# A change to a kernel

A Trainium2 kernel in raw Bass. Each change is traced through the code before it is run; then its result is given, and at the end why.

## The inputs

From the reference program:

~~~python
D_MODEL = 2048
BATCH = 1
SEQ = 256
DEPTH = 1
POOL_WINDOWS = (2, 4, 8, 16)
POOL_GROUP = D_MODEL // 8
POOL_WIDTH = POOL_GROUP * len(POOL_WINDOWS)
ATTN_HEADS = 16
ATTN_KV_HEADS = 4
ATTN_HEAD_DIM = 64
ATTN_WINDOW = 128
ATTN_BLOCK = 128
Q_WIDTH = ATTN_HEADS * ATTN_HEAD_DIM
KV_WIDTH = ATTN_KV_HEADS * ATTN_HEAD_DIM
RET_HEADS = 4
RET_KEY_DIM = 256
RET_VALUE_DIM = 512
RET_CHUNK = 128
RQK_WIDTH = RET_HEADS * RET_KEY_DIM
RV_WIDTH = RET_HEADS * RET_VALUE_DIM
FFN_HIDDEN = 5632
RMS_EPS = 1e-6
N_BRANCHES = 3
IN_SPLITS = (POOL_WIDTH, Q_WIDTH, KV_WIDTH, KV_WIDTH, RQK_WIDTH, RQK_WIDTH, RV_WIDTH, RV_WIDTH)
IN_WIDTH = int(sum(IN_SPLITS))
IN_OFFSETS = tuple(int(o) for o in np.cumsum(IN_SPLITS)[:-1])
kernel_name = "hybrid_gated_pool_swa_retention_macaron"
_drawn_inputs = setup_inputs
def setup_inputs(seed: int = 0) -> dict:
    key = jax.random.key(seed)
    ks = jax.random.split(key, 32)
    f32 = jnp.float32
    def dense(k, shape, fan_in):
        return jax.random.normal(k, shape, f32) * (fan_in ** -0.5)
    def gain(k, shape):
        return 1.0 + 0.05 * jax.random.normal(k, shape, f32)
    L, D, F = DEPTH, D_MODEL, FFN_HIDDEN
    return {
        "x": jax.random.normal(ks[0], (BATCH, SEQ, D), f32),
        "ffn1_pre": gain(ks[1], (L, D)),
        "ffn1_up": dense(ks[2], (L, D, 2 * F), D),
        "ffn1_down": dense(ks[3], (L, F, D), F),
        "ffn1_post": gain(ks[4], (L, D)),
        "mix_pre": gain(ks[5], (L, D)),
        "w_in": dense(ks[6], (L, D, IN_WIDTH), D),
        "pool_w": dense(ks[7], (L, len(POOL_WINDOWS), POOL_GROUP, POOL_GROUP), POOL_GROUP),
        "pool_scale": gain(ks[8], (L, POOL_WIDTH)),
        "attn_sinks": jax.random.normal(ks[9], (L, ATTN_HEADS), f32),
        "ret_norm": gain(ks[10], (L, RV_WIDTH)),
        "w_pool_out": dense(ks[11], (L, POOL_WIDTH, D), POOL_WIDTH),
        "w_attn_out": dense(ks[12], (L, Q_WIDTH, D), Q_WIDTH),
        "w_ret_out": dense(ks[13], (L, RV_WIDTH, D), RV_WIDTH),
        "w_gate": dense(ks[14], (L, D, N_BRANCHES * D), D),
        "w_out": dense(ks[15], (L, D, D), D),
        "mix_post": gain(ks[16], (L, D)),
        "ffn2_pre": gain(ks[17], (L, D)),
        "ffn2_up": dense(ks[18], (L, D, 2 * F), D),
        "ffn2_down": dense(ks[19], (L, F, D), F),
        "ffn2_post": gain(ks[20], (L, D)),
    }
def setup_inputs(seed=0):
    import zlib
    import numpy as np
    out = dict(_drawn_inputs(seed))
    spreads = {}
    factors = {'ret_norm': 3.008, 'ffn2_post': 3.634, 'pool_scale': 3.216, 'attn_sinks': 2.86}
    for name, (base, spread) in spreads.items():
        noise = np.random.default_rng([zlib.crc32(name.encode()), seed]).standard_normal(out[name].shape)
        drawn = base * np.exp(spread * noise) if base else spread * noise
        out[name] = __import__('jax').numpy.asarray(drawn.astype(out[name].dtype))
    for name, factor in factors.items():
        out[name] = (out[name] * factor).astype(out[name].dtype)
    return out
~~~

## The kernel

This version passes the check below. Parts that the changes do not touch are left out, as marked.

~~~python
import concourse.bass as bass
from concourse import mybir
from contextlib import ExitStack
P = 128
D = 2048
SEQ = 256
MT = SEQ // P
FFN = 5632
STRIP = 512
CH = D // STRIP
SLOTS = 4
KG = 2
LINE = 512
EPS = 1e-6
POOL_WINDOWS = (2, 4, 8, 16)
PG = 256
HEADS = 16
KVH = 4
QPK = HEADS // KVH
DH = 64
RKD = 256
RVD = 512
OFF_XP, OFF_K, OFF_RQ, OFF_RV, OFF_RG = 0, 2048, 2560, 4608, 6656
KD, KF = D // P, FFN // P
GD = KD // KG
GF = KF // KG
GH = GD // 2
# ... lines 28 to 33 stand in the diff
NST = NUP - 1
S_TILES = 2 * NQUAD
S_K0 = KD - S_TILES
SECTIONS = [("first0", 1, 2 * GD, 2), ("up0", NST, 2 * GD, 2), ("down0", CH // 2, 2 * GF, 2),
            ("kv", 1, GD, 1), ("heads", KVH, 4 * GD, 4), ("merge", CH, 4 * GD + 2 * GH, 6), ("out", CH // 2, 2 * GD, 2),
            ("first1", 1, 2 * GD, 2), ("up1", NST, 2 * GD, 2), ("down1", CH // 2, 2 * GF, 2)]
def section_starts():
    groups, strips, g, s = {}, {}, 0, 0
    for name, iters, ng, ns in SECTIONS:
        groups[name], strips[name] = (g, ng), (s, ns)
        g, s = g + iters * ng, s + iters * ns
    return groups, strips
SQ = 32
SPLIT_PIECES = ("x0", "x1", "x2", "merged", "ret", "pool", "pv1", "pv0")
def bank_uses():
    uses, count = {}, [0, 0, 0, 0]
# ... lines 50 to 61 left out
    def strassen(f):
        use(f"s{f}", 2, 3)
        for _ in range(NST):
# ... lines 65 to 86 left out
def hybrid_trunk(nc, t, out):
# ... lines 88 to 94 left out
    up = [grouped(t["ffn1_up"][0]), grouped(t["ffn2_up"][0])]
# ... lines 96 to 100 left out
    with ctx:
# ... lines 102 to 114 left out
        w_raw = sb("w_raw", [P, SLOTS, KG * STRIP], f32)
        w_hi = sb("w_hi", [P, SLOTS, KG * STRIP], f32r)
        w_lo = sb("w_lo", [P, SLOTS, KG * STRIP], f32r)
# ... lines 118 to 156 left out
        act_raw = sb("act_raw", [P, NUP, P // SQ, MT, 4, SQ], f32, at=r + strip_bytes)
# ... lines 158 to 213 left out
        def sem(name):
            return ctx.enter_context(nc.semaphore(name))
        w_landed = [sem(f"w_landed{s}") for s in range(SLOTS)]
        block1_landed = [sem(f"block1_landed{s}") for s in range(SLOTS)]
        w_rounded = sem("w_rounded")
        w_split = sem("w_split")
# ... lines 220 to 242 left out
        sq_added = sem("sq_added")
        mean_ready = sem("mean_ready")
        rs_ready = sem("rs_ready")
        max_ready = sem("max_ready")
        exp_done = sem("exp_done")
        prob_ready = sem("prob_ready")
        o_squares = sem("o_squares")
        ret_ready = sem("ret_ready")
        k_now_ready = sem("k_now_ready")
        v_rounded = sem("v_rounded")
        inner_rounded = sem("inner_rounded")
        inner_split = sem("inner_split")
        dve_step = sem("dve_step")
        blocks_turned = sem("blocks_turned")
        hid_landed = sem("hid_landed")
        hid_rounded = sem("hid_rounded")
# ... lines 259 to 264 stand in the diff
        h_scaled_ready = sem("h_scaled_ready")
        s_summed = sem("s_summed")
        s_rounded = sem("s_rounded")
        s_split = sem("s_split")
# ... lines 269 to 274 stand in the diff
            assert G0[sec][0] % SLOTS == 0 and G0[sec][1] % SLOTS == 0
            return 16 * (G0[sec][0] // SLOTS + i * (G0[sec][1] // SLOTS) + n // SLOTS + 1)
        def two_blocks(n):
            return n < 2 * GD
        def block_landed(g, n):
            return 16 * (g * (2 * GD // SLOTS) + n // SLOTS + 1)
        def before(i, iters):
            return nc.s_assert_within(i - 1, 0, iters - 2, skip_runtime_bounds_check_because="it stands inside If(i > 0)")
        def pair_of(sec, k):
            return (S0[sec][0] + k) % 2
        def strip_in_pair(sec, i, k):
            return (S0[sec][0] + k) // 2 + i * (S0[sec][1] // 2)
        def use(piece, b, n=0, of=USES):
            u = of[piece, b]
            step = u[1] - u[0] if len(u) > 1 else 0
            assert all(u[j] == u[0] + j * step for j in range(len(u)))
            return u[0] + n * step
        def wait_strip(eng, sec, i, n):
            eng.wait_ge(w_used, group(sec, i, n) + 1 + SLOTS)
        def wait_strip_read(eng, sec, i, k):
            eng.wait_ge(acc_read[pair_of(sec, k)], strip_in_pair(sec, i, k) + 2)
        def wait_filled(eng, piece, b, n=0):
            eng.wait_ge(filled[b], use(piece, b, n) + 1)
        def wait_read(eng, piece, b, n=0):
            eng.wait_ge(read[b], use(piece, b, n) + 2)
        def wait_rounded(eng, piece, b, n=0):
            eng.wait_ge(rounded[b], use(piece, b, n, SPLITS) + 1)
# ... lines 302 to 314 left out
        def turns(f, p):
            return NUP * f + p + 1
        def wait_turned_in(eng, f, p):
            eng.wait_ge(hid_landed, 16 * NQ * NQ * turns(f, p))
        def raw_tile(p, m):
            return act_raw[:, p, :, m, :, :].rearrange("p q k i -> p k q i")
        def act_tile(a, p, m):
            return a[:, 4 * p:4 * p + 4, m * P:(m + 1) * P].rearrange("p k (q i) -> p k q i", i=SQ)
        def quad(f, i, j):
            return NQUAD * (NST * f + i) + j
        QUAD_GATE = {ng: j for j, (ng, nu, k) in enumerate(QUADS)}
        QUAD_UP = {nu: j for j, (ng, nu, k) in enumerate(QUADS)}
        T_SLOT = (1, 0, 1)
        COMBINED = ("u4", "hid")
        def wait_combined(eng, f, i, what):
            eng.wait_ge(combined, len(COMBINED) * (NST * f + i) + COMBINED.index(what) + 1)
        def w_cols(sec, n):
# ... lines 332 to 337 stand in the diff
        DVE_CHUNKS = (CH, CH, CH)
        def wait_h(eng, blk, m, c):
            on_dve = DVE_CHUNKS[blk]
            if c < on_dve:
                eng.wait_ge(h_ready, MT * sum(DVE_CHUNKS[:blk]) + m * on_dve + c + 1)
            else:
                eng.wait_ge(h_ready_pool, MT * sum(CH - d for d in DVE_CHUNKS[:blk]) + m * (CH - on_dve) + c - on_dve + 1)
        MEAN = {"pre0": 0, "post0": 1, "pre1": 3, "o": 4, "post1": 4 + KVH, "pre2": 6 + KVH, "post2": 7 + KVH}
        MEAN_ROW = {"pre0": 0, "post0": 1, "pre1": 2, "o": 3, "post1": 4, "pre2": 5, "post2": 6}
        AHEAD = {"down0": 0, "merge": CH // 2, "out": CH // 2 + CH, "down1": CH + CH}
        SQUARES, at = {}, 0
        for name, sets in (("pre0", 1), ("down0", CH), ("pre1", 1), ("out", CH), ("pre2", 1), ("down1", CH)):
            SQUARES[name], at = at, at + sets * MT
        NCONST = 7
        ctx.enter_context(nc.allow_non_contiguous_dma(reason="a few KB of gains, one element for each partition"))
        block = ctx.enter_context(nc.Block())
        def per_k_tile(v):
            return v.rearrange("(k p) -> p k", p=P)
        def by_k_tile(v):
            return v.rearrange("(k p) -> k p", p=P)
        def wait_last_y(eng, blk, m):
            if m == 0:
                eng.wait_ge(y_ready, (blk + 1) * CH // 2)
            else:
                wait_strip_read(eng, ("down0", "out", "down1")[blk], CH // 2 - 1, 1)
        @block.sync
# ... lines 364 to 369 stand in the diff
                return w_raw[:, s, :].rearrange("p (kk n) -> p kk n", kk=KG)
            def load_two_blocks(sec, i, n, src0, src1):
                s, half = n % SLOTS, STRIP // 2
                sp.wait_ge(w_split, group(sec, i, n) + 1)
                sp.dma_start(slot(s)[:, :, 0:half], src0).then_inc(w_landed[s], 16)
                sp.dma_start(slot(s)[:, :, half:], src1).then_inc(block1_landed[s], 16)
            def up_loads(f):
                for n in range(2 * GD):
                    load(f"first{f}", 0, n, up[f][n % GD][:, :, (n // GD) * FFN:(n // GD) * FFN + STRIP])
                    if f == 0 and n in (0, 1, 3, 4):
                        if n == 0:
                            load_x_cols(0, STRIP // 2, x_first_landed)
                            load_x_cols(STRIP // 2, STRIP, x_landed[0])
                        else:
                            load_x((n + 2) // 2)
                source = {n: (k, 0) for n, k in PLAIN_GATE}
                source.update({n: (k, FFN) for n, k in PLAIN_UP})
                for ng, nu, k in QUADS:
                    source[ng], source[nu] = (k, 0), (k, FFN)
                with sp.Fori(0, NST) as i:
                    for n in range(2 * GD):
                        if n - SLOTS in QUAD_GATE:
                            sp.wait_ge(t_summed, 3 * (quad(f, i, QUAD_GATE[n - SLOTS]) + 1))
                            sp.sem_inc(slot_summed, 1)
                        if n - SLOTS in QUAD_UP:
                            sp.wait_ge(t_summed, 3 * (quad(f, i, QUAD_UP[n - SLOTS]) + 1))
                            sp.sem_inc(slot_summed, 1)
                        k, half = source[n]
# ... lines 398 to 403 stand in the diff
                        load(f"down{f}", i, n, down[f][n % GF][:, :, ds((2 * i + n // GF) * STRIP, STRIP)])
            def load_x_cols(lo, hi, landed):
                cols = slice(lo, hi)
                sp.dma_start(h[:, :, cols], t["x"][0].rearrange("(m p) n -> p m n", p=P)[:, :, cols]).then_inc(landed, 16)
            def load_x(c):
                load_x_cols(c * STRIP, (c + 1) * STRIP, x_landed[c])
            def store(m, c):
                wait_h(sp, 2, m, c)
                sp.dma_start(out[0][m * P:(m + 1) * P, c * STRIP:(c + 1) * STRIP],
                             h[:, m, c * STRIP:(c + 1) * STRIP]).then_inc(out_landed, 16)
            up_loads(0)
            down_loads(0)
            for n in range(GD):
                load("kv", 0, n, w_in[n][:, :, OFF_K:OFF_K + STRIP])
            with sp.Fori(0, KVH) as g:
# ... lines 419 to 427 left out
            with sp.Fori(0, CH) as c:
# ... lines 429 to 436 left out
            with sp.Fori(0, CH // 2) as i:
# ... lines 438 to 444 left out
            sp.wait_ge(out_landed, 16 * MT * CH)
        @block.gpsimd
        def _(pool):
# ... lines 448 to 451 left out
            for f, name in ((1, "mix_pre"), (2, "ffn2_pre")):
                pool.dma_start(pre_gain[:, f, :], per_k_tile(t[name][0])).then_inc(consts_landed, 16)
            pool.dma_start(ret_gain[:, :], per_k_tile(t["ret_norm"][0])).then_inc(consts_landed, 16)
            pool.dma_start(pool_gain[:, :], per_k_tile(t["pool_scale"][0])).then_inc(consts_landed, 16)
            pool.dma_start(dist[:, :], t["c_dist"]).then_inc(consts_landed, 16)
            pool.dma_start(neg_slope[:, :], t["c_neg_slope"]).then_inc(consts_landed, 16)
            pool.dma_start(sink[:, :], on_all(t["attn_sinks"][0], HEADS)).then_inc(consts_landed, 16)
            pool.wait_ge(setup_done, 1)
            def rsqrt(what, dst, g=0):
                pool.wait_ge(mean_ready, MEAN[what] + g + 1)
                pool.tensor_tensor(dst, mean_sq[:, MEAN_ROW[what], :], minus_half[:, :], ALU.pow).then_inc(rs_ready, 1)
            def turn_hidden(f, p):
                pool.wait_ge(blocks_turned, turns(f, p))
                pool.sem_inc(turn_begun, 1)
                for q in range(NQ):
# ... lines 467 to 472 stand in the diff
                    row = MEAN_ROW[f"post{blk}"]
                    pool.wait_ge(mean_ready, MEAN[f"post{blk}"] + m + 1)
                    pool.tensor_tensor(rs_post[:, blk, m:m + 1], mean_sq[:, row, m:m + 1], minus_half[:, m:m + 1],
                                       ALU.pow).then_inc(rs_ready, 1)
                    pool.wait_ge(rs_ready, MEAN[f"post{blk}"] + m + 1)
                    for c in range(DVE_CHUNKS[blk], CH):
                        if c == CH - 1:
                            wait_last_y(pool, blk, m)
                        hc, y = four(h[:, m, c * STRIP:(c + 1) * STRIP]), tile(ys[blk], 4 * c, m)
                        scaled["n"] += 1
                        pool.tensor_scalar(y, y, rs_post[:, blk, m:m + 1], None, ALU.mult).then_inc(y_scaled, 1)
# ... lines 484 to 491 stand in the diff
            wait_strip(pool, "down0", CH // 2 - 1, 2 * GF - 1)
            def tables(g):
                pool.dma_start(decay[:, :], t["c_decay"][g]).then_inc(tables_landed, 16)
                pool.dma_start(band[:, :], t["c_band"][g]).then_inc(tables_landed, 16)
                pool.dma_start(pool_w[:, :, :], t["pool_w"][0][g].rearrange("(k p) n -> p k n", p=P)).then_inc(tables_landed, 16)
            tables(0)
            rsqrt("pre1", rs_pre[:, 1, :])
            for g in range(KVH):
                rsqrt("o", rs_o[:, :], g)
                if g + 1 < KVH:
                    tables(g + 1)
            wait_filled(pool, "o", 3, KVH - 1)
            wait_read(pool, "inner", 0, KVH - 1)
# ... lines 505 to 524 stand in the diff
                        xl = lo[:, kt + kk, m * P:(m + 1) * P]
                        wh = w_hi[:, s, kk * STRIP:(kk + 1) * STRIP]
                        wl = w_lo[:, s, kk * STRIP:(kk + 1) * STRIP]
                        pe.matmul(pair[m][:, :], xh, wh, start=(first and kk == 0), stop=False)
                        pe.matmul(pair[m][:, :], xh, wl, start=False, stop=False)
                        mm = pe.matmul(pair[m][:, :], xl, wh, start=False, stop=(last and kk == KG - 1))
                if MT - 1 in tiles:
                    mm.then_inc(w_used, 1)
                elif last:
                    mm.then_inc(tile0_done, 1)
            def tile_by_tile(product, ns, between):
                for m in range(MT):
                    for j, n in enumerate(ns):
                        product(n, (m,))
                        if (m, j) in between:
                            between[m, j]()
# ... lines 541 to 606 left out
            def seven_products(f, i, j):
                sec = f"up{f}"
# ... lines 609 to 613 left out
                def w(n, kk):
                    cols = slice(kk * STRIP, (kk + 1) * STRIP)
                    return w_hi[:, n % SLOTS, cols], w_lo[:, n % SLOTS, cols]
# ... lines 617 to 623 left out
                pe.wait_ge(w_split, group(sec, i, ng) + 1 + SLOTS)
# ... lines 625 to 630 left out
                pe.wait_ge(w_split, group(sec, i, nu) + 1 + SLOTS)
# ... lines 632 to 644 left out
            def swiglu(f):
# ... lines 646 to 651 left out
                    head(first_product, None, lambda c, m: transpose_h(2, c, m))
                for n in range(SLOTS if f == 1 else 0, 2 * GD):
                    first_product(n)
                    if f == 0 and n in (0, 2, 4):
                        for half in range(2):
                            transpose_x(n // 2 + 1, half)
                    if n == 11:
                        scaled_transposes(f)
                with pe.Fori(0, NST) as i:
                    sec = f"up{f}"
                    gate_of, up_of = dict(PLAIN_GATE), dict(PLAIN_UP)
                    for n in range(2 * GD):
                        if n in gate_of:
                            products(sec, i, n, xT_hi, xT_lo, KG * gate_of[n], 0, gate_of[n] == 0, False)
                        if n in QUAD_UP:
# ... lines 667 to 673 stand in the diff
                                    cols = slice(kk * STRIP, (kk + 1) * STRIP)
                                    mm = three(acc[pair_of(sec, 1)][m][:, :], xT_hi[:, k + kk, rows], xT_lo[:, k + kk, rows],
                                               w_hi[:, s, cols], w_lo[:, s, cols], m == 1 and k + kk == 0,
                                               n == 2 * GD - 1 and kk == KG - 1)
                            mm.then_inc(w_used, 1)
                with pe.Fori(0, CH // 2) as i:
                    def product(n, tiles=range(MT)):
                        k = n % GF
                        if n < GF and n % 2 == 0:
                            pe.wait_ge(hid_split, turns(f, n // 2))
                        products(f"down{f}", i, n, act_hi, act_lo, KG * k, n // GF, k == 0, k == GF - 1, tiles)
                    for n in range(2 * GF - SLOTS):
                        product(n)
                    tail(product, 2 * GF, i, CH // 2 - 1, (lambda c, m: transpose_h(1, c, m)) if f == 0 else None)
            pe.sem_inc(w_used, SLOTS)
            pe.sem_inc(t_used, 2)
            for b in range(4):
                pe.sem_inc(read[b], 1)
            for q in range(2):
                pe.sem_inc(acc_read[q], 1)
# ... lines 694 to 768 left out
            def inner_values(b, block, m, start, stop):
                cols = slice(block * P, (block + 1) * P)
                pe.matmul(bank[b][:, :], inner_hi[:, cols], v_hi[:, m, :], start=start, stop=False)
                pe.matmul(bank[b][:, :], inner_hi[:, cols], v_lo[:, m, :], start=False, stop=False)
                return pe.matmul(bank[b][:, :], inner_lo[:, cols], v_hi[:, m, :], start=False, stop=stop)
            with pe.Fori(0, KVH) as g:
# ... lines 775 to 840 left out
            with pe.Fori(0, CH) as c:
# ... lines 842 to 868 left out
            with pe.Fori(0, CH // 2) as i:
# ... lines 870 to 874 left out
                head(product, i, transpose_merged)
                for n in range(SLOTS, 2 * GD - SLOTS):
                    product(n)
                tail(product, 2 * GD, i, CH // 2 - 1, lambda c, m: transpose_h(2, c, m))
            for c in (2, 3):
                transpose_h(2, c, 0)
            swiglu(1)
        @block.scalar
        def _(act):
            def round_group(sec, i, n):
                ahead = n + SLOTS
                def round_it(block1=None):
                    s = n % SLOTS
                    act.wait_ge(w_landed[s], group_landed(sec, i, ahead))
                    if block1 is not None:
                        act.wait_ge(block1_landed[s], block1)
# ... lines 891 to 896 stand in the diff
                    with act.If(i < KVH - 1):
                        round_it(block_landed(i + 1, ahead - 4 * GD))
                    with act.If(i > KVH - 2):
                        round_it()
                elif sec == "heads" and two_blocks(ahead):
                    round_it(block_landed(i, ahead))
                else:
                    round_it()
            def transposed_hi(name, c, m, gain):
                b, n = chunk_bank(name, c, m)
                wait_filled(act, name, b, n)
                if gain is None:
                    last = act.activation(tile(xT_hi, 4 * c, m), four(bank[b][:, :]), ACT.Copy)
                else:
                    for k in range(4):
                        last = act.activation(xT_hi[:, 4 * c + k, m * P:(m + 1) * P], bank[b][:, k * P:(k + 1) * P],
                                              ACT.Copy, scale=gain[:, 4 * c + k:4 * c + k + 1])
                last.then_inc(rounded[b], 1)
            def x_hi(c):
                for half in range(2):
                    b, n = half_bank(c, half)
                    wait_filled(act, "x0", b, n)
                    for kk in range(2):
                        k = 4 * c + 2 * half + kk
                        last = act.activation(xT_hi[:, k, :], bank[b][:, kk * SEQ:(kk + 1) * SEQ], ACT.Copy,
                                              scale=pre_gain[:, 0, k:k + 1])
# ... lines 923 to 944 left out
            def hidden_hi(f, p):
                wait_turned_in(act, f, p)
                for m in range(MT):
                    last = act.activation(act_tile(act_hi, p, m), raw_tile(p, m), ACT.Copy)
# ... lines 949 to 978 left out
            def swiglu(f):
                sec = f"first{f}"
                for n in range(2 * GD):
# ... lines 982 to 989 left out
                    if n == GD - 1:
# ... lines 991 to 993 left out
                        for m in range(MT):
                            last = act.activation(gate_sb[:, m, :], acc[pair][m][:, :], ACT.Silu,
                                                  scale=rs_pre[:, 2 * f, m:m + 1])
                        last.then_inc(acc_read[pair], 1)
                    if n == 14:
                        act.wait_ge(s_summed, f + 1)
                        act.activation(s_hi[:, :, :, :].rearrange("p a b n -> p (a b n)"),
                                       s_raw[:, :, :, :].rearrange("p a b n -> p (a b n)"), ACT.Copy).then_inc(s_rounded, 1)
                sec = f"up{f}"
                with act.Fori(0, NST) as i:
                    for n in range(2 * GD):
                        round_group(sec, i, n)
                        if n in T_AT:
                            j, pair = T_AT[n]
                            act.wait_ge(t_summed, 3 * quad(f, i, j) + 2 * pair + 1)
                            act.activation(t_pair(t_hi, j, pair), t_pair(t_raw, j, pair), ACT.Copy).then_inc(t_rounded, 1)
                        if n == 12:
                            wait_filled(act, f"p{f}", 0, i)
                            act.activation(p1_sb[:, :], bank[0][:, :], ACT.Copy).then_inc(read[0], 1)
                        if n == 15:
                            wait_strip_read(act, sec, i, 0)
                            for m in range(MT):
                                last = act.activation(gate_sb[:, m, :], gate_sb[:, m, :], ACT.Silu,
                                                      scale=rs_pre[:, 2 * f, m:m + 1])
                            last.then_inc(silu_done, 1)
                        if n in (12, 13):
                            with act.If(i > NST - 2):
                                if n == 12:
                                    wait_quad_used(act, f, NST - 1, 1)
# ... lines 1023 to 1025 left out
                wait_quad_used(act, f, NST - 1, NQUAD - 1)
                with act.Fori(0, CH // 2) as i:
                    def hook(n):
                        if n % 2 == 0 and n // 2 + 2 < NUP:
# ... lines 1030 to 1035 left out
            act.sem_inc(squares, 1)
            act.sem_inc(o_squares, 1)
# ... lines 1038 to 1040 left out
            act.activation(warm[:, :], minus_half[:, 0:1], ACT.Copy)
            round_group("first0", 0, -SLOTS)
            wait_filled(act, "gains", 3)
            act.activation(pre_gain[:, 0, :], bank[3][:, 0:KD], ACT.Copy).then_inc(read[3], 1)
# ... lines 1045 to 1058 left out
            def k_tile0():
                wait_filled(act, "k", 0)
                act.activation(kT[:, :, 0:P], bank[0][:, :].rearrange("p (g n) -> p g n", n=P), ACT.Copy).then_inc(read[0], 1)
            def ret_hi(g):
                for half in range(2):
                    wait_filled(act, "ret", half, g)
                    for kk in range(2):
                        k = g * 4 + (2 * half + kk)
                        last = act.activation(retT_hi[:, ds(k, 1), :].rearrange("p a n -> p (a n)"),
                                              bank[half][:, kk * SEQ:(kk + 1) * SEQ], ACT.Copy, scale=ret_gain[:, ds(k, 1)])
                    last.then_inc(rounded[half], 1)
            def strip_out(g, n, k, func):
# ... lines 1071 to 1073 left out
                for m in range(MT):
                    last = act.activation(gate_sb[:, m, :], acc[pair][m][:, :], func, scale=rs_pre[:, 1, m:m + 1])
# ... lines 1076 to 1083 left out
            def att_hi(g, m):
                wait_filled(act, f"pv{m}", 1, g)
                act.activation(attT_hi[:, ds(2 * g, 2), m * P:(m + 1) * P],
                               bank[1][:, 0:2 * P].rearrange("p (k n) -> p k n", n=P), ACT.Copy).then_inc(rounded[1], 1)
            with act.Fori(0, KVH) as g:
                for n in range(4 * GD):
# ... lines 1090 to 1095 left out
                    if n == 7:
                        strip_out(g, n, 0, ACT.Copy)
                    if n == 8:
                        wait_filled(act, "q", 0, g)
                        act.activation(qT[:, :, :].rearrange("p k n -> p (k n)"), bank[0][:, :], ACT.Copy,
                                       scale=DH ** -0.5).then_inc(read[0], 1)
                    if n == 10:
                        wait_filled(act, "pool", 1, g)
                        for kk in range(2):
                            last = act.activation(poolT_hi[:, ds(2 * g + kk, 1), :].rearrange("p a n -> p (a n)"),
                                                  bank[1][:, kk * SEQ:(kk + 1) * SEQ], ACT.Copy,
                                                  scale=pool_gain[:, ds(2 * g + kk, 1)])
# ... lines 1108 to 1110 left out
                    if n == 14:
                        wait_filled(act, "probT1", 2, g)
                        act.activation(pT[:, 0:2, :].rearrange("p h n -> p (h n)"), bank[2][:, :], ACT.Copy).then_inc(read[2], 1)
                    if n == 16:
                        att_hi(g, 1)
                    if n == 17:
                        wait_filled(act, "rq", 0, g)
                        act.activation(rqT[:, :, :].rearrange("p k n -> p (k n)"), bank[0][:, :], ACT.Copy).then_inc(read[0], 1)
                    if n == 18:
                        exps(g, 0)
                    if n == 21:
                        wait_filled(act, "probT0", 2, g)
                        act.activation(pT[:, :, 0:P], bank[2][:, :].rearrange("p (h n) -> p h n", n=P), ACT.Copy).then_inc(read[2], 1)
                    if n == 20:
                        wait_read(act, "inner", 0, g)
                        act.activation(inner_hi[:, :], innerT[:, :], ACT.Copy).then_inc(inner_rounded, 1)
                    if n == 23:
                        wait_strip(act, "heads", g, n)
                        act.wait_ge(rs_ready, MEAN["pre1"] + 1)
                        for m in range(MT):
                            last = act.activation(v_hi[:, m, :], acc[pair_of("heads", 2)][m][:, :], ACT.Copy,
                                                  scale=rs_pre[:, 1, m:m + 1])
# ... lines 1133 to 1144 left out
            with act.Fori(0, CH) as c:
                for n in range(NM - SLOTS):
# ... lines 1147 to 1150 left out
                    if n in (7, 19, 31):
                        k = (7, 19, 31).index(n)
# ... lines 1153 to 1156 left out
                        for m in range(MT):
                            last = act.activation(gate_sb[:, m, :], acc[pair][m][:, :], ACT.Sigmoid,
                                                  scale=rs_pre[:, 1, m:m + 1])
                        last.then_inc(acc_read[pair], 1)
                tail("merge", c, NM, CH - 1, lambda: None, lambda: None, "merged", None)
            boundary("merge", NM, CH - 1, "merged", None)
            with act.Fori(0, CH // 2) as i:
                output_strips("out", i, GD, "x2", pre_gain[:, 2, :])
            boundary("out", 2 * GD, CH // 2 - 1, "x2", pre_gain[:, 2, :])
            for c in (DVE_CHUNKS[1] - 1, CH - 1):
                wait_h(act, 1, 1, c)
            swiglu(1)
        @block.vector
        def _(dve):
            step = {"base": 0, "n": 0}
            def link(ins, i=0, per=0):
                step["n"] += 1
                ins.then_inc(dve_step, 1)
# ... lines 1175 to 1182 stand in the diff
                if gain is None:
                    last = dve.tensor_tensor(tile(xT_lo, 4 * c, m), four(bank[b][:, :]),
                                             tile(xT_hi, 4 * c, m).bitcast(f32), ALU.subtract)
                else:
                    for k in range(4):
                        cols = slice(m * P, (m + 1) * P)
                        last = dve.scalar_tensor_tensor(xT_lo[:, 4 * c + k, cols], bank[b][:, k * P:(k + 1) * P],
                                                        gain[:, 4 * c + k:4 * c + k + 1], xT_hi[:, 4 * c + k, cols].bitcast(f32),
                                                        ALU.mult, ALU.subtract)
                last.then_inc(read[b], 1)
            def x_lo(c):
                for half in range(2):
                    b, n = half_bank(c, half)
                    wait_rounded(dve, "x0", b, n)
                    for kk in range(2):
                        k = 4 * c + 2 * half + kk
                        last = dve.scalar_tensor_tensor(xT_lo[:, k, :], bank[b][:, kk * SEQ:(kk + 1) * SEQ],
                                                        pre_gain[:, 0, k:k + 1], xT_hi[:, k, :].bitcast(f32),
                                                        ALU.mult, ALU.subtract)
                    last.then_inc(read[b], 1)
            def hidden_lo(f, p):
# ... lines 1204 to 1207 left out
                for m in range(MT):
                    last = dve.tensor_tensor(act_tile(act_lo, p, m), raw_tile(p, m), act_tile(act_hi, p, m).bitcast(f32), ALU.subtract)
                last.then_inc(hid_split, 1)
            def add_squares(blk, sec, i, k, m):
                dve.wait_ge(squares, SQUARES[sec] + i * 2 * MT + k * MT + m + 2)
                dve.wait_ge(sq_added, MT * (blk * CH + 2 * i + k) + m + 1)
                dve.tensor_tensor(sq_post[:, blk, m:m + 1], sq_post[:, blk, m:m + 1], sq_strip[:, k, m:m + 1],
                                  ALU.add).then_inc(sq_added, 1)
# ... lines 1216 to 1219 left out
            def output_mean(blk, m):
                scale = 1.0 if blk == 1 else 4.0
                dve.wait_ge(sq_added, MT * (CH * (blk + 1) - 1) + m + 2)
                dve.tensor_scalar(mean_sq[:, MEAN_ROW[f"post{blk}"], m:m + 1], sq_post[:, blk, m:m + 1], scale / D,
                                  scale * EPS, ALU.mult, ALU.add).then_inc(mean_ready, 1)
            def updates(blk, m):
                dve.wait_ge(rs_ready, MEAN[f"post{blk}"] + m + 1)
                for c in range(DVE_CHUNKS[blk]):
# ... lines 1228 to 1230 left out
                    dve.scalar_tensor_tensor(hc, tile(ys[blk], 4 * c, m), rs_post[:, blk, m:m + 1], hc,
                                             ALU.mult, ALU.add).then_inc(h_ready, 1)
# ... lines 1233 to 1279 left out
            def input_mean(blk):
                dve.wait_ge(squares, SQUARES[f"pre{blk}"] + MT + 1)
                dve.tensor_scalar(mean_sq[:, MEAN_ROW[f"pre{blk}"], :], sq_pre[:, :], 1.0 / D, EPS, ALU.mult, ALU.add).then_inc(mean_ready, 1)
# ... lines 1283 to 1292 left out
            def tile0_inputs(f):
                for k in range(GD - NQUAD, GD):
                    wait_read(dve, f"x{2 * f}", *(half_bank(k // 2, k % 2) if f == 0 else chunk_bank("x2", k // 2, 0)))
                dve.tensor_tensor(a_tile0[:, :, :], xT_hi[:, S_K0:, 0:P].bitcast(f32), xT_lo[:, S_K0:, 0:P].bitcast(f32), ALU.add)
# ... lines 1297 to 1306 left out
            def token_sums(f):
# ... lines 1308 to 1312 left out
                link(dve.tensor_tensor(s_raw[:, 0, :, :], a22, a21, ALU.subtract))
                link(dve.scalar_tensor_tensor(s_raw[:, 1, :, :], s_raw[:, 0, :, :], -1.0, a11, ALU.mult, ALU.subtract))
                dve.tensor_tensor(s_raw[:, 2, :, :], a11, a21, ALU.subtract)
                dve.tensor_tensor(s_raw[:, 3, :, :], a12, s_raw[:, 1, :, :], ALU.add).then_inc(s_summed, 1)
            def quad_blocks(j):
                s = QUADS[j][0] % SLOTS
                return w_raw[:, s:s + 2, :].rearrange("p s (kk n) -> p (s kk) n", kk=KG)
            def sum13(f, i, j):
                sec, (ng, nu, k) = f"up{f}", QUADS[j]
# ... lines 1322 to 1325 left out
                dve.tensor_tensor(t_pair(t_raw, j, 0), b[:, 0::3, :], b[:, 2:3, :].broadcast_to([P, 2, STRIP]),
                                  ALU.add).then_inc(t_summed, 1)
            def sum24(f, i, j):
# ... lines 1329 to 1331 left out
                dve.tensor_tensor(t[:, 2, :], t[:, 0, :], b[:, 3, :], ALU.add).then_inc(t_summed, 1)
                dve.wait_ge(t_summed, 3 * quad(f, i, j) + 2)
                dve.tensor_tensor(t[:, 3, :], t[:, 2, :], b[:, 1, :], ALU.add).then_inc(t_summed, 1)
# ... lines 1335 to 1339 left out
            def swiglu(f):
                sec = f"first{f}"
                for n in range(2 * GD):
# ... lines 1343 to 1355 left out
                    if n == 15:
                        dve.wait_ge(s_rounded, f + 1)
                        dve.tensor_tensor(s_lo[:, :, :, :].rearrange("p a b n -> p (a b n)"),
                                          s_raw[:, :, :, :].rearrange("p a b n -> p (a b n)"),
                                          s_hi[:, :, :, :].rearrange("p a b n -> p (a b n)").bitcast(f32), ALU.subtract).then_inc(s_split, 1)
# ... lines 1361 to 1368 left out
                sec = f"up{f}"
                gate, upper = acc[pair_of(sec, 0)], acc[pair_of(sec, 1)]
                with dve.Fori(0, NST) as i:
                    for n in range(2 * GD):
# ... lines 1373 to 1377 left out
                        if n in T_AT:
# ... lines 1379 to 1381 left out
                            dve.tensor_tensor(t_pair(t_lo, j, pair), t_pair(t_raw, j, pair),
                                              t_pair(t_hi, j, pair).bitcast(f32), ALU.subtract).then_inc(t_split, 1)
                        if n == 13:
# ... lines 1385 to 1387 left out
                            dve.tensor_tensor(u2_sb[:, :], p1_sb[:, :], bank[2][:, :], ALU.add).then_inc(read[2], 1)
                            wait_turned_in(dve, f, i)
                            dve.tensor_tensor(gate_sb[:, 0, :], p1_sb[:, :], gate[0][:, :], ALU.add)
                            wait_read(dve, f"p{f}", 2, i)
                            wait_filled(dve, f"p{f}", 3, i)
                            dve.tensor_tensor(u3_sb[:, :], u2_sb[:, :], bank[3][:, :], ALU.add).then_inc(read[3], 1)
                            wait_read(dve, f"p{f}", 3, i)
                            dve.scalar_tensor_tensor(gate_sb[:, 1, :], u3_sb[:, :], to_tile1[:, 0:1], gate[1][:, :],
                                                     ALU.mult, ALU.add).then_inc(acc_read[pair_of(sec, 0)], 1)
                        if n == 14:
                            wait_filled(dve, f"p{f}", 1, i)
                            dve.tensor_tensor(u4_sb[:, :], u2_sb[:, :], bank[1][:, :], ALU.add).then_inc(combined, 1)
                            dve.tensor_tensor(u5_sb[:, :], u3_sb[:, :], bank[1][:, :], ALU.add).then_inc(read[1], 1)
                        if n in (13, 14):
                            with dve.If(i > NST - 2):
# ... lines 1403 to 1405 left out
                    dve.tensor_tensor(hid_sb[:, 0, :], upper[0][:, :], u4_sb[:, :], ALU.subtract)
                    wait_read(dve, f"p{f}", 1, i)
                    dve.scalar_tensor_tensor(hid_sb[:, 1, :], u5_sb[:, :], to_tile1[:, 1:2], upper[1][:, :],
                                             ALU.mult, ALU.add).then_inc(acc_read[pair_of(sec, 1)], 1)
                    dve.wait_ge(silu_done, NST * f + i + 1)
# ... lines 1411 to 1419 left out
                with dve.Fori(0, CH // 2) as i:
                    def hook(n):
                        if n % 2 == 0 and n // 2 + 2 < NUP:
# ... lines 1423 to 1428 left out
            dve.sem_inc(w_split, SLOTS)
# ... lines 1430 to 1457 left out
            def ret_lo(g):
                for half in range(2):
                    wait_rounded(dve, "ret", half, g)
                    for kk in range(2):
                        k = g * 4 + (2 * half + kk)
                        last = dve.scalar_tensor_tensor(retT_lo[:, ds(k, 1), :].rearrange("p a n -> p (a n)"),
                                                        bank[half][:, kk * SEQ:(kk + 1) * SEQ], ret_gain[:, ds(k, 1)],
                                                        retT_hi[:, ds(k, 1), :].rearrange("p a n -> p (a n)").bitcast(f32),
                                                        ALU.mult, ALU.subtract)
                    last.then_inc(read[half], 1)
            LINKS = 9
            def biased_scores(g, m):
                w = P * (m + 1)
                for hd in range(QPK):
# ... lines 1472 to 1474 left out
                    last = dve.scalar_tensor_tensor(s_sb[:, hd, 0:w], dist[:, 2 * P - w:2 * P], neg_slope[:, ds(QPK * g + hd, 1)],
                                                    bank[b][:, col:col + w], ALU.mult, ALU.add)
                    if hd >= 2:
                        last.then_inc(read[b], 1)
            def maxima(g, m):
# ... lines 1480 to 1483 left out
                dve.tensor_tensor(sink_arg[:, :], neg_max[:, :], sink[:, ds(QPK * g, QPK)], ALU.add).then_inc(max_ready, 1)
            def probabilities(g, m):
                w = P * (m + 1)
                dve.wait_ge(exp_done, 2 * g + (1 if m == 1 else 2))
                link(dve.tensor_tensor(den[:, :], den[:, :], sink_exp[:, :], ALU.add), g, LINKS)
# ... lines 1489 to 1492 left out
            def att_lo(g, m):
                wait_rounded(dve, f"pv{m}", 1, g)
                hi = attT_hi[:, ds(2 * g, 2), m * P:(m + 1) * P].bitcast(f32)
                dve.tensor_tensor(attT_lo[:, ds(2 * g, 2), m * P:(m + 1) * P],
                                  bank[1][:, 0:2 * P].rearrange("p (k n) -> p k n", n=P), hi, ALU.subtract).then_inc(read[1], 1)
            step["base"], step["n"] = step["base"] + step["n"], 0
            with dve.Fori(0, KVH) as g:
# ... lines 1500 to 1502 left out
                for n in range(4 * GD):
# ... lines 1504 to 1517 left out
                    if n == 10:
# ... lines 1519 to 1521 left out
                        for kk in range(2):
                            last = dve.scalar_tensor_tensor(poolT_lo[:, ds(2 * g + kk, 1), :].rearrange("p a n -> p (a n)"),
                                                            bank[1][:, kk * SEQ:(kk + 1) * SEQ], pool_gain[:, ds(2 * g + kk, 1)],
                                                            poolT_hi[:, ds(2 * g + kk, 1), :].rearrange("p a n -> p (a n)").bitcast(f32),
                                                            ALU.mult, ALU.subtract)
# ... lines 1527 to 1550 left out
                    if n == 21:
                        dve.wait_ge(inner_rounded, g + 1)
                        dve.tensor_tensor(inner_lo[:, :], innerT[:, :], inner_hi[:, :].bitcast(f32), ALU.subtract).then_inc(inner_split, 1)
                    if n == 23:
                        dve.wait_ge(v_rounded, g + 1)
                        for m in range(MT):
                            last = dve.scalar_tensor_tensor(v_lo[:, m, :], acc[pair_of("heads", 2)][m][:, :], rs_pre[:, 1, m:m + 1],
                                                            v_hi[:, m, :].bitcast(f32), ALU.mult, ALU.subtract)
# ... lines 1559 to 1561 left out
                    if n == 26:
# ... lines 1563 to 1565 left out
                        dve.tensor_scalar(mean_sq[:, MEAN_ROW["o"], :], sq_o[:, :], 1.0 / RVD, EPS, ALU.mult, ALU.add).then_inc(mean_ready, 1)
# ... lines 1567 to 1577 left out
            def gated(c, k, m):
# ... lines 1579 to 1583 left out
                return dve.tensor_tensor(mc, mc, hid_sb[:, m, :], ALU.add)
            with dve.Fori(0, CH) as c:
                for n in range(NM - SLOTS):
# ... lines 1587 to 1590 left out
                    if n in (11, 23):
                        k = (11, 23).index(n)
# ... lines 1593 to 1612 left out
            with dve.Fori(0, CH // 2) as i:
# ... lines 1614 to 1651 left out
~~~

## The check

Each version is built for the chip and then run in the instruction-level simulator with its race detector on. The run must end, and the outputs must be finite and agree with the reference within bounds. A version can fail by a data race, a semaphore race, a deadlock, NaN or inf, wrong values, a read of memory that it has not written, or a refusal by the build. The simulator fills memory that was never written with NaN and refuses most reads of bytes that still belong to an earlier tile.

## Change 1, to the kernel above

~~~diff
--- before.py
+++ after.py
@@ -28,6 +28,7 @@
 NUP = FFN // STRIP
 WARM_UP = 2
 QUADS = ((5, 6, 5), (9, 10, 6), (12, 13, 7))
+DMA_REST = (7, 11, 14)
 PLAIN_GATE = ((0, 0), (1, 1), (2, 2), (3, 3), (4, 4))
 PLAIN_UP = ((7, 0), (8, 1), (11, 2), (14, 3), (15, 4))
 NQUAD = len(QUADS)
@@ -259,6 +260,7 @@
         turn_begun = sem("turn_begun")
         t_summed = sem("t_summed")
         slot_summed = sem("slot_summed")
+        slot_free = sem("slot_free")
         t_rounded = sem("t_rounded")
         t_split = sem("t_split")
         t_used = sem("t_used")
@@ -269,6 +271,8 @@
         combined = sem("combined")
         silu_done = sem("silu_done")
         hid_split = sem("hid_split")
+        hi_negated = sem("hi_negated")
+        lo_landed = [sem(f"lo_landed{r}") for r in range(len(DMA_REST))]
         def group(sec, i, n):
             return G0[sec][0] + i * G0[sec][1] + n
         def group_landed(sec, i, n):
@@ -332,6 +336,10 @@
             return slice(STRIP, KG * STRIP) if sec in ("up0", "up1") and n in QUAD_UP else slice(0, KG * STRIP)
         def t_pair(a, j, pair):
             return a[:, T_SLOT[j], 2 * pair:2 * pair + 2, :]
+        def by_dma(sec, n):
+            return sec in ("up0", "up1") and n in DMA_REST
+        def wait_lo_landed(eng, sec, i, n):
+            eng.wait_ge(lo_landed[DMA_REST.index(n)], 16 * (NST * ("up0", "up1").index(sec) + i + 1))
         T_AT = {ng - 3 + pair: (j, pair) for j, (ng, nu, k) in enumerate(QUADS) for pair in range(2)}
         def wait_quad_used(eng, f, i, j):
             eng.wait_ge(t_used, quad(f, i, j) + 3)
@@ -364,6 +372,9 @@
         def _(sp):
             def load(sec, i, n, src):
                 s = n % SLOTS
+                if by_dma(sec, n - SLOTS):
+                    wait_lo_landed(sp, sec, i, n - SLOTS)
+                    sp.sem_inc(slot_free, 1)
                 sp.wait_ge(w_split, group(sec, i, n) + 1)
                 sp.dma_start(slot(s), src).then_inc(w_landed[s], 16)
             def slot(s):
@@ -398,6 +409,10 @@
                         load(f"up{f}", i, n, up[f][k][:, :, ds(i * STRIP + STRIP + half, STRIP)])
                     sp.wait_ge(t_summed, 3 * (quad(f, i, NQUAD - 1) + 1))
                     sp.sem_inc(slot_summed, 1)
+                    for n in range(2 * GD - SLOTS, 2 * GD):
+                        if n in DMA_REST:
+                            wait_lo_landed(sp, f"up{f}", i, n)
+                            sp.sem_inc(slot_free, 1)
             def down_loads(f):
                 with sp.Fori(0, CH // 2) as i:
                     for n in range(2 * GF):
@@ -467,6 +482,11 @@
                     for to in range(NQ):
                         pool.dma_start(act_raw[to * SQ:(to + 1) * SQ, ds(p, 1), q, :, :, :].rearrange("p a m k i -> p (a m) k i"),
                                      blocks[q * SQ:(q + 1) * SQ, to, :, :, :]).then_inc(hid_landed, 16)
+            def rest_by_dma(f, i):
+                for j, n in enumerate(DMA_REST):
+                    s = n % SLOTS
+                    pool.wait_ge(hi_negated, len(DMA_REST) * (NST * f + i) + j + 1)
+                    pool.dma_start(w_lo[:, s, :].bitcast(f32), w_raw[:, s, :], accum_op=ALU.add).then_inc(lo_landed[j], 16)
             scaled = {"n": 0}
             def residual(blk):
                 for m in range(MT):
@@ -484,8 +504,10 @@
                         pool.wait_ge(y_scaled, scaled["n"])
                         pool.tensor_tensor(hc, hc, y, ALU.add).then_inc(h_ready_pool, 1)
             rsqrt("pre0", rs_pre[:, 0, :])
-            with pool.Fori(0, NUP) as p:
-                turn_hidden(0, p)
+            with pool.Fori(0, NST) as i:
+                turn_hidden(0, i)
+                rest_by_dma(0, i)
+            turn_hidden(0, NST)
             wait_strip_read(pool, "up0", NST - 1, 1)
             pool.dma_start(post_gain[:, :], on_all(t["ffn1_post"][0], D)).then_inc(gain_landed, 16)
             residual(0)
@@ -505,20 +527,27 @@
             pool.dma_start(post_gain[:, :], on_all(t["mix_post"][0], D)).then_inc(gain_landed, 16)
             residual(1)
             rsqrt("pre2", rs_pre[:, 2, :])
-            with pool.Fori(0, NUP) as p:
-                turn_hidden(1, p)
+            with pool.Fori(0, NST) as i:
+                turn_hidden(1, i)
+                rest_by_dma(1, i)
+            turn_hidden(1, NST)
             wait_strip_read(pool, "up1", NST - 1, 1)
             pool.dma_start(post_gain[:, :], on_all(t["ffn2_post"][0], D)).then_inc(gain_landed, 16)
             residual(2)
         @block.tensor
         def _(pe):
+            def wait_weights(sec, i, n):
+                if by_dma(sec, n):
+                    pe.wait_ge(w_rounded, group(sec, i, n) + 1 + SLOTS)
+                    wait_lo_landed(pe, sec, i, n)
+                pe.wait_ge(w_split, group(sec, i, n) + 1 + SLOTS)
             def products(sec, i, n, hi, lo, kt, k, first, last, tiles=range(MT)):
                 s = n % SLOTS
                 pair = acc[pair_of(sec, k)]
                 if first and tiles[0] == 0:
                     pe.wait_ge(acc_read[pair_of(sec, k)], strip_in_pair(sec, i, k) + 1)
                 if tiles[0] == 0:
-                    pe.wait_ge(w_split, group(sec, i, n) + 1 + SLOTS)
+                    wait_weights(sec, i, n)
                 for kk in range(KG):
                     for m in tiles:
                         xh = hi[:, kt + kk, m * P:(m + 1) * P]
@@ -667,7 +696,7 @@
                             seven_products(f, i, QUAD_UP[n])
                         if n in up_of:
                             s, k = n % SLOTS, KG * up_of[n]
-                            pe.wait_ge(w_split, group(sec, i, n) + 1 + SLOTS)
+                            wait_weights(sec, i, n)
                             for kk in range(KG):
                                 for m in range(MT):
                                     rows = slice(m * P, (m + 1) * P)
@@ -891,6 +920,8 @@
                     act.wait_ge(w_used, group(sec, i, ahead) + 1)
                     cols = w_cols(sec, ahead)
                     act.activation(w_hi[:, s, cols], w_raw[:, s, cols], ACT.Copy).then_inc(w_rounded, 1)
+                    if by_dma(sec, ahead):
+                        act.activation(w_lo[:, s, cols], w_raw[:, s, cols], ACT.Copy, scale=-1.0).then_inc(hi_negated, 1)
                 if sec == "kv" and ahead >= GD:
                     round_it(block_landed(0, ahead - GD))
                 elif sec == "heads" and ahead >= 4 * GD:
@@ -1175,8 +1206,12 @@
                 dve.wait_ge(dve_step, step["base"] + i * per + step["n"])
             def rest_group(sec, i, n):
                 s, cols = n % SLOTS, w_cols(sec, n + SLOTS)
+                if by_dma(sec, n + SLOTS):
+                    return
+                groups = 2 if by_dma(sec, n + SLOTS + 1) else 1
                 dve.wait_ge(w_rounded, group(sec, i, n + SLOTS) + 1)
-                dve.tensor_tensor(w_lo[:, s, cols], w_raw[:, s, cols], w_hi[:, s, cols].bitcast(f32), ALU.subtract).then_inc(w_split, 1)
+                dve.tensor_tensor(w_lo[:, s, cols], w_raw[:, s, cols], w_hi[:, s, cols].bitcast(f32),
+                                  ALU.subtract).then_inc(w_split, groups)
             def transposed_lo(name, c, m, gain):
                 b, n = chunk_bank(name, c, m)
                 wait_rounded(dve, name, b, n)
~~~

### Trace

1. The diff, hunk by hunk.
   - `DMA_REST = (7, 11, 14)` is new. These groups use slots 3, 3 and 2.
   - New semaphores: `slot_free`, `hi_negated` and `lo_landed[0..2]`.
   - New helpers: `by_dma` and `wait_lo_landed`, whose target is 16·(NST·f+i+1).
   - sync: `load` waits for `lo_landed` of group n-4. The end of each up trip waits for group 14.
   - gpsimd: `rest_by_dma` accumulates `w_raw` into `w_lo`. The two `Fori(0, NUP)` loops become NST trips plus one last `turn_hidden`.
   - tensor: `wait_weights` waits on `w_rounded`, `lo_landed` and `w_split`. It is used in `products` and in the plain up branch.
   - scalar: a second activation writes -w into `w_lo` and increments `hi_negated`.
   - vector: `rest_group` skips the three groups, and the group before each one increments `w_split` by 2.

2. Arithmetic and operand legality. ACT writes `w_lo = -round(w_raw)`, and the DMA then adds `w_raw`, giving raw minus hi. The same copy rounding produces `w_hi`, so the residual is the one the vector engine made. The DMA is issued by `pool`, and the Trainium skill's DMA page allows accumulate only from GpSimd. `.bitcast(f32)` on the destination avoids a float32r cast. Both sides are SBUF, [128, 1024]. The operands are legal.

3. Is `w_lo` free when ACT writes it? For group 7 of a trip, slot 3, ACT first passes `act.wait_ge(w_used, group(sec, i, ahead) + 1)`. `w_used` is primed by `pe.sem_inc(w_used, SLOTS)`, so the target means PE has finished group 3. PE itself waited for the split of group 3. That closes the overwrite.

4. Is `w_raw` kept until the DMA has read it? Group 11 is the next load into slot 3, and `by_dma(sec, 7)` makes SP wait for `lo_landed[0]`. Group 15 waits for group 11. Group 14 (slot 2) is next overwritten by group 2 of the following trip, and the trip-end loop over 12..15 waits for `lo_landed[2]`. This holds. That wait needs only ACT's step n = 10, which needs no load from the next trip, so it adds no cycle by itself.

5. The `w_split` count. It is primed with 4, and after group G it reads G+5. In up0 the first group is G0 = 16, since `first0` has 2·GD = 16 groups. Group 6 is G = 22. DVE adds 2 there, moving the count from 26 to 28, which is the target of group 7 (23+1+4). Group 8 then brings it to 29, its own target 24+1+4. Groups 10 and 13 do the same for 11 and 14. The counts agree.

6. The pool order. Trip i turns block i, then does the three DMAs. `turn_hidden(0, i)` needs `blocks_turned >= i + 1`. DVE at n == 13 of trip i waits for block i to have landed, so DVE must signal that block earlier. The exact line lies in a part left out. `hi_negated` targets are 3i+1, 3i+2 and 3i+3, incremented by ACT in the order 7, 11, 14. That sequence matches.

7. The new PE wait on `w_rounded`:
   `pe.wait_ge(w_rounded, group(sec, i, n) + 1 + SLOTS)`.
   The question is whether `w_rounded` is primed with SLOTS as `w_split` and `w_used` are. ACT increments it once per group, in group order, starting with `round_group("first0", 0, -SLOTS)` for group 0. The DVE reader of the same semaphore is `dve.wait_ge(w_rounded, group(sec, i, n + SLOTS) + 1)`, followed by a read of `w_hi` for group G = group(n + SLOTS). Its target is G+1, without an offset. If the counter were primed with 4, that wait would pass four groups too early, and DVE would read `w_hi` before ACT wrote it. The passing code therefore requires that `w_rounded` reads G+1 after group G. Some ACT setup lines are left out, but the unchanged DVE wait fixes the base.

8. Numbers for group 7 of trip 0 in up0.
   - G = 23. PE waits for `w_rounded >= 23 + 1 + 4 = 28`.
   - The count reads 24 after group 23, so 28 is reached only when group 27 (n = 11) has been rounded.
   - ACT rounds group 27 in `round_group("up0", 0, 7)`, behind `act.wait_ge(w_used, 27 + 1)`.
   - `w_used` starts at 4 and gains 1 per group consumed. With groups 0..22 consumed it reads 27. The 28th count comes from `mm.then_inc(w_used, 1)` after the matmuls of group 23.
   - Those matmuls stand behind the PE wait for 28.

9. Could another increment break the circle? ACT can still round groups 24, 25 and 26: their targets 25, 26 and 27 are met once PE has consumed up to group 22. That leaves `w_rounded` at 27, one short. `wait_weights` stands before the matmuls in the PE stream, so the increment cannot run ahead of it. No other printed instruction increments `w_rounded`. The circle is PE waiting for ACT's group 27 and ACT waiting for PE's group 23.

10. Does something fail before this point? Groups of `first0` are not `by_dma`, so their PE wait is unchanged. The first DMA, for group 7, is ordered behind `hi_negated` and ACT's own writes. PE never reaches its `lo_landed` wait. The remaining uses, groups 11 and 14 and those of up1, repeat the same offset.

11. Weighing. Slot reuse, the double `w_split` increments, the DMA accumulate and the pool order close as far as the printed lines go. The offset SLOTS on `w_rounded`, a counter that is not primed, demands a group that ACT cannot round until PE passes the wait. This is certain on every schedule, in the first trip of up0 at group 7. The forecast is that the kernel stalls there with PE and ACT waiting on each other.

Verdict before the run: it deadlocks (chance of passing: 4 in 100).

### Result

The version deadlocked.

~~~text
DeadlockException: Deadlock detected!
simulate(): machine quiescent with 7 timeline(s) still parked — deadlock:
  Core 0: ACT waits for PE, PE waits for ACT.
  The program has branches, so an instruction said to be still to come may never run.
  Core 0: ACT is stuck at I-7030 (Activation, kernel.py:922): w_used (Sem110) is 27 and must be >= 28. PE I-2782 (Matmult, kernel.py:559) adds 1 on each pass of its loop, and PE is stuck in that loop at I-11905; 231 more instructions would add to it.
  Core 0: PE is stuck at I-11905 (FusedRegOps, just before kernel.py:626): w_rounded (Sem108) is 27 and must be >= 28. ACT I-6970 (Activation, kernel.py:922) adds 1 on each pass of its loop, and ACT is stuck in that loop at I-7030; 238 more instructions would add to it.
  Core 0: DVE is stuck at I-9393 (RegisterAlu, just before kernel.py:1417): t_rounded (Sem166) is 3 and must be >= 4. ACT I-6988 (Activation, kernel.py:1040) adds 1 on each pass of its loop, and ACT is stuck in that loop at I-7030; 11 more instructions would add to it.
  Core 0: PL is stuck at I-2233 (DMACopy, kernel.py:489): hi_negated (Sem176) is 1 and must be >= 2. ACT I-6994 (Activation, kernel.py:924) adds 1 on each pass of its loop, and ACT is stuck in that loop at I-7030; 5 more instructions would add to it.
  Core 0: SP is stuck at I-327 (EventSemaphore, just before kernel.py:379): lo_landed1 (Sem178) is 0 and must be >= 16. PL I-2233 (DMACopy, kernel.py:489) would add 16, but PL is stuck at it; 1 more instruction would add to it.
~~~

## Trying a fix

Steps 7 to 9 found this. PE is stuck at `w_rounded` 27, needing 28, for group 23; ACT is stuck at `w_used` 27, needing 28, for group 27. The target must drop `SLOTS`, because `w_rounded` is not primed. No other printed wait on it carries that offset.

~~~diff
--- before.py
+++ after.py
@@ -539,5 +539,5 @@
             def wait_weights(sec, i, n):
                 if by_dma(sec, n):
-                    pe.wait_ge(w_rounded, group(sec, i, n) + 1 + SLOTS)
+                    pe.wait_ge(w_rounded, group(sec, i, n) + 1)
                     wait_lo_landed(pe, sec, i, n)
                 pe.wait_ge(w_split, group(sec, i, n) + 1 + SLOTS)
~~~

Group 23 then asks for `w_rounded >= 24`, which ACT reaches once PE has used group 19, so the circle is gone. Later increments come from ACT in order, after the counted ones. The DMA path now runs to its end for the first time: the accumulate's values, its reads of `w_raw` and the pool order in later trips are new exposure. By the printed lines `lo_landed` and `hi_negated` guard them, so a pass is likely. Chance of passing: 82 in 100.

The patched version passed the check.

The pass confirms that the lowered target removes the cycle; the patched version was not run on a chip. The patch cures the fault and gives up no overlap or part of the change. Deleting that wait is another place, untested: `lo_landed` already stands behind `hi_negated`. The forecast's "for the first time" needs a limit: SP waiting on `lo_landed1` had passed `lo_landed[0]`, so group 7's accumulate had landed. No run tested the other hunks alone.

## Why change 1 failed

The rule comes from the code: an offset of SLOTS belongs only to counters that start at SLOTS, such as `w_split` and `w_used`. Before the change PE did not wait on ACT's counter at these groups. Its `w_split` wait stood behind DVE's subtraction, which itself followed ACT's rounding.

A chip would hang too, since the waits themselves cannot be met; the Trainium skill's page on debugging hangs lists unsatisfiable semaphore waits as a cause. No chip run is shown.

The trace in hindsight. The forecast was right. Steps 7 and 8 decided it and hold: the unchanged DVE wait fixed the base of the counter, and the arithmetic then closed the circle.

The message settles two points that rested on lines left out: the start value of `w_rounded`, and the `w_used` counts of the quad groups inside `seven_products`. It also shows that Pool had passed its first `turn_hidden` and reached its second accumulate. Step 6 rests on an unseen `blocks_turned` increment. The patched version keeps the pool order and the double `w_split` increment that steps 5 and 6 examined, and it passed with both.

To carry over. When a change makes another engine wait on an existing semaphore, derive the target from that semaphore's own start value and existing waits. In a slot ring, an offset of SLOTS copied from a primed counter to an unprimed one asks for a group that cannot be produced until the waiter moves.
